# A change to a kernel

A Trainium2 kernel in Tile. Each change is traced through the code before it is run; then its result is given, and at the end why.

## The inputs

From the reference program:

~~~python
D_MODEL = 1024
BATCH = 1
SEQ = 512
DEPTH = 1
MIX_WIDTH = D_MODEL
ATTN_WIDTH = MIX_WIDTH // 2
LRU_WIDTH = MIX_WIDTH - ATTN_WIDTH
DIFF_HEAD_DIM = 64
DIFF_V_DIM = 2 * DIFF_HEAD_DIM
N_DIFF_HEADS = ATTN_WIDTH // DIFF_V_DIM
ROPE_DIM = DIFF_HEAD_DIM // 4
ROPE_THETA = 500000.0
Q_BLOCK = 128
LRU_BLOCKS = 8
LRU_BLOCK_WIDTH = LRU_WIDTH // LRU_BLOCKS
CONV_WIDTH = 4
CONV_PAD = (2, 1)
LRU_C = 8.0
N_DIRS = 2
N_KEYS = 128
N_EXPERTS = N_KEYS * N_KEYS
PEER_HEADS = 8
PEER_TOPK = 16
DIM_KEY = 128
HALF_KEY = DIM_KEY // 2
PEER_BLOCK = 128
PLE_DIM = 256
POS_OFFSET_MAX = 1024
EPS = 1e-6
Q_COLS = N_DIFF_HEADS * 2 * DIFF_HEAD_DIM
K_COLS = N_DIFF_HEADS * 2 * DIFF_HEAD_DIM
V_COLS = N_DIFF_HEADS * DIFF_V_DIM
IN_COLS = Q_COLS + K_COLS + V_COLS + 2 * LRU_WIDTH
kernel_name = "hybrid_diffattn_rglru_peer_encoder"
~~~

The reference program's inputs, by name, type and shape:

~~~text
x: float32 [1, 512, 1024]
p: float32 [1, 1, 512, 256]
positions: int32 [1, 512]
norm_mix_g: float32 [1, 1024]
w_in: float32 [1, 1024, 2560]
lambda_q1: float32 [1, 64]
lambda_k1: float32 [1, 64]
lambda_q2: float32 [1, 64]
lambda_k2: float32 [1, 64]
diff_norm_g: float32 [1, 128]
conv_w: float32 [1, 4, 512]
conv_b: float32 [1, 512]
lru_wa: float32 [1, 2, 8, 64, 64]
lru_ba: float32 [1, 2, 512]
lru_wx: float32 [1, 2, 8, 64, 64]
lru_bx: float32 [1, 2, 512]
lru_lambda: float32 [1, 2, 512]
lru_norm_g: float32 [1, 512]
w_out: float32 [1, 1024, 1024]
norm_ffn_g: float32 [1, 1024]
peer_wq: float32 [1, 1024, 1024]
peer_keys1: float32 [1, 128, 64]
peer_keys2: float32 [1, 128, 64]
peer_u: float32 [1, 16384, 1024]
peer_v: float32 [1, 16384, 1024]
norm_ple_g: float32 [1, 1024]
ple_w_gate: float32 [1, 1024, 1024]
ple_w_proj: float32 [1, 256, 1024]
final_norm_g: float32 [1024]
~~~

## The kernel

This version passes the check below. Parts that the changes do not touch are left out, as marked.

~~~python
import math
from contextlib import ExitStack
import numpy as np
import concourse.bass as bass
import concourse.tile as tile
from concourse import mybir
from concourse.masks import make_identity
from concourse._compat import with_exitstack
F32 = mybir.dt.float32
R = mybir.dt.float32r
BF = mybir.dt.bfloat16
HF = mybir.dt.float16
I32 = mybir.dt.int32
U32 = mybir.dt.uint32
AF = mybir.ActivationFunctionType
ALU = mybir.AluOpType
AX = mybir.AxisListType
PSUM = bass.MemoryType.PSUM
P = 128
D = 1024
DK = D // P
T = 512
NT = T // P
EPS = 1e-6
HEADS = 8
K = 16
ROPE_THETA = 500000.0
LAMBDA_INIT = 0.8 - 0.6 * math.exp(-0.3 * 0)
NEG = -3.0e38
ND_U, ND_V = 3, 3
TB = 16
GBUFS = 4
KEEP = 26
G_SCALE = 2.0 ** 14
RO_AT = [2, 1, 1, 1, 1, 1, 1, 0, 0, 1, 0, 0, 1, 0, 0, 1, 0, 0, 1, 1, 9]
TOP_FIRST, TOP_THEN, MAKE, SIDE_1, SIDE, BG_V, HOT_DVE, PREP, SIDE_2 = 2.2, 1.0, 0.5, 0.6, 1.2, 1.2, 4, 60, 2.1
LAST = 3
N_AT = 15, 17, 17
C_MIX, C_FFN, C_PLE, C_CW, C_CB, C_BA, C_BX, C_LAM, C_LNG, C_DNG = 0, 8, 16, 24, 40, 44, 52, 60, 68, 72
N_VEC = 73
ROW_LEN = [K // (a + 1) for a in range(K)]
ROW_START = [sum(ROW_LEN[:a]) for a in range(K)]
NCAND = sum(ROW_LEN)
@with_exitstack
def trunk(ctx, tc, x, xT, pT, pos, w_lru, w_qkv, w_out, w_q, keys, wab, w_gate, w_proj,
          vec, row, ut, u, v, out, dbg=None):
    nc = tc.nc
    const = ctx.enter_context(tc.tile_pool(name="const", bufs=1, reuse_waits="tile"))
    ident = const.tile([P, P], F32, name="ident")
    make_identity(nc, ident)
    ones = const.tile([P, P], F32, name="ones")
    nc.gpsimd.memset(ones, 1.0)
    vc = const.tile([P, N_VEC], F32, name="vc")
    nc.scalar.dma_start(vc, vec)
    warm = const.tile([P, 1], F32, name="warm")
    nc.scalar.activation(warm, ones[:, 0:1], AF.Sqrt)
    acts = [const.tile([P, 16], F32, name=f"act{i}") for i in range(2)]
    const.tile([P, 8], F32, name="pad")
    dng = const.tile([P, 1], F32, name="dng")
    nc.vector.tensor_scalar(dng, vc[:, C_DNG:C_DNG + 1], 1.0 - LAMBDA_INIT, None, op0=ALU.mult)
    h = const.tile([P, NT, D], F32, name="h")
    rstd = const.tile([P, 4, NT], F32, name="rstd")
    xn = const.tile([P, NT, D], F32, name="xn")
    def col(c):
        return vc[:, c:c + 1]
    def split(src, hi, lo, scale=None):
        nc.scalar.activation(hi, src, AF.Copy, scale=1.0 if scale is None else scale)
        if scale is None:
            return nc.vector.tensor_sub(lo, src, hi.bitcast(F32))
        else:
            return nc.vector.scalar_tensor_tensor(lo, src, scale, hi.bitcast(F32), op0=ALU.mult, op1=ALU.subtract)
    def mm3(ps, lh, ll, rh, rl, first, last):
        nc.tensor.matmul(ps, lhsT=lh, rhs=rh, start=first, stop=False)
        nc.tensor.matmul(ps, lhsT=lh, rhs=rl, start=False, stop=False)
        nc.tensor.matmul(ps, lhsT=ll, rhs=rh, start=False, stop=last)
    def rsqrt_mean(dst, ss, n):
        nc.vector.tensor_scalar(dst, ss, 1.0 / n, EPS, op0=ALU.mult, op1=ALU.add)
        nc.scalar.activation(dst, dst, AF.Sqrt)
        nc.vector.reciprocal(dst, dst)
    def bcast_rows(pool, ps, cols):
        for i, c in enumerate(cols):
            dg = pool.tile([P, P], F32, tag="diag", name="dg", bufs=2)
            nc.vector.tensor_scalar(dg, ident, c, None, op0=ALU.mult)
            nc.tensor.matmul(ps[:, i * P:(i + 1) * P], lhsT=ones, rhs=dg, start=True, stop=True)
    xp = ctx.enter_context(tc.tile_pool(name="xp", bufs=1, reuse_waits="tile"))
    e0 = ExitStack()
    psb = e0.enter_context(tc.tile_pool(name="psb", bufs=1, space=PSUM, reuse_waits="tile"))
    nx = ExitStack()
    def wq_load(hd):
        w = nw.tile([P, DK, P], F32, tag="w", name="w")
        nc.sync.dma_start(w, w_q[hd])
        wh = nw.tile([P, DK, P], R, tag="wh", name="wh")
        wl = nw.tile([P, DK, P], R, tag="wl", name="wl")
        split(w, wh, wl)
        return wh, wl
    def x_norm2(t):
        nc.scalar.activation(xn[:, t, :], h[:, t, :], AF.Square, accum_out=rstd[:, 3, t:t + 1])
        rsqrt_mean(rstd[:, 2, t:t + 1], rstd[:, 3, t:t + 1], D)
        nc.vector.scalar_tensor_tensor(xn[:, t, :], h[:, t, :], rstd[:, 2, t:t + 1], gffn, op0=ALU.mult, op1=ALU.mult)
    def x_turn(t):
        for k2 in range(2):
            pt = psb.tile([P, 4, P], F32, tag="tr", name="pt", bufs=2)
            for k in range(4):
                nc.tensor.transpose(pt[:, k, :], xn[:, t, (4 * k2 + k) * P:(4 * k2 + k + 1) * P], ident)
            split(pt, x2h[:, 4 * k2:4 * k2 + 4, t * P:(t + 1) * P], x2l[:, 4 * k2:4 * k2 + 4, t * P:(t + 1) * P])
    def q_mm(ps, wh, wl, half):
        ts = slice(0, T) if half is None else slice(half * T // 2, (half + 1) * T // 2)
        for k in range(DK):
            mm3(ps[:, ts], wh[:, k, :], wl[:, k, :], x2h[:, k, ts], x2l[:, k, ts], k == 0, k == DK - 1)
    with ExitStack() as st:
        res = st.enter_context(tc.tile_pool(name="res", bufs=1, reuse_waits="tile"))
        wk = st.enter_context(tc.tile_pool(name="wk", bufs=2, reuse_waits="tile"))
        sm_ = ExitStack()
        mm = sm_.enter_context(tc.tile_pool(name="mm", bufs=4, space=PSUM, reuse_waits="tile"))
        qk = xn
        vhl = xp.tile([P, 2, NT, T], R, tag="xa", name="vhl")
        ugz = xp.tile([P, 2, 4, T], F32, tag="xb", name="ugz")
        vh, vl, uc, gz = vhl[:, 0], vhl[:, 1], ugz[:, 0], ugz[:, 1]
        sq8 = res.tile([P, 8], F32, name="sq8")
        res.tile([P, 16], F32, name="pad")
        s1 = ExitStack()
        ga = s1.enter_context(tc.tile_pool(name="ga", bufs=1, reuse_waits="tile"))
        gates_ = [ga.tile([P, 8, T], F32, name="gates0"), xp.tile([P, 8, T], F32, tag="xd", name="gates1")]
        av = xp.tile([P, 8, T], F32, tag="xc", name="av")
        def gate(i):
            return gates_[i // 8][:, i % 8, :]
        sx = ExitStack()
        ra = sx.enter_context(tc.tile_pool(name="ra", bufs=1, side="right", reuse_waits="tile"))
        wr = sx.enter_context(tc.tile_pool(name="wr", bufs=2, side="right", reuse_waits="tile"))
        sg_ = ExitStack()
        wg = sg_.enter_context(tc.tile_pool(name="wg", bufs=2, side="right", reuse_waits="tile"))
        xgh = ra.tile([P, DK, T], R, name="xgh")
        xgl = ra.tile([P, DK, T], R, name="xgl")
        def lru_w(ct):
            w = wr.tile([P, DK, P], F32, tag="w", name="w", bufs=3)
            nc.sync.dma_start(w, w_lru[ct])
            wh = wr.tile([P, DK, P], R, tag="wh", name="wh")
            wl = wr.tile([P, DK, P], R, tag="wl", name="wl")
            split(w, wh, wl)
            return wh, wl
        def x_load(k2):
            xr = wr.tile([P, 2, T], F32, tag="w", name="xr", bufs=3)
            nc.sync.dma_start(xr, xT[2 * k2 * P:2 * (k2 + 1) * P, :].rearrange("(k p) t -> p k t", p=P))
            for kk in range(2):
                k = 2 * k2 + kk
                split(xr[:, kk, :], xgh[:, k, :], xgl[:, k, :], scale=col(C_MIX + k))
# ... lines 147 to 150 left out
        def x_norm():
            for t in range(NT):
                nc.sync.dma_start(h[:, t, :], x[t * P:(t + 1) * P, :])
                nc.scalar.activation(gates_[1][:, 4:6, :].rearrange("p a b -> p (a b)"), h[:, t, :], AF.Square,
                                     accum_out=rstd[:, 3, t:t + 1])
            rsqrt_mean(rstd[:, 0, :], rstd[:, 3, :], D)
        rb = ra.tile([P, T], F32, name="rb")
        sp = res.tile([P, 8], F32, name="sp")
        spz = res.tile([P, 8], F32, name="spz")
        spw = res.tile([P, 8], F32, name="spw")
        ncl = res.tile([P, 2, 8], F32, name="ncl")
        lam = res.tile([P, 4], F32, name="lam")
        sin = res.tile([P, NT, 8], F32, name="sin")
        cos = res.tile([P, NT, 8], F32, name="cos")
        def rates():
# ... lines 166 to 181 left out
            lamv = wk.tile([P, 4, 64], F32, name="lamv", bufs=1)
# ... lines 183 to 189 left out
        def rotary():
            posi = wk.tile([P, NT], I32, name="posi", bufs=1)
            nc.sync.dma_start(posi, pos)
            posf = wk.tile([P, NT], F32, name="posf", bufs=1)
            nc.vector.tensor_copy(posf, posi)
            invf = wk.tile([P, 8], F32, name="invf", bufs=1)
            for i in range(8):
                nc.gpsimd.memset(invf[:, i:i + 1], float(np.float32(ROPE_THETA ** (-2.0 * i / 16.0))))
            ang = wk.tile([P, NT, 8], F32, name="ang", bufs=1)
            nc.vector.tensor_tensor(ang, posf[:, :, None].to_broadcast([P, NT, 8]),
                                    invf[:, None, :].to_broadcast([P, NT, 8]), op=ALU.mult)
            rnd = wk.tile([P, NT, 8], F32, name="rnd", bufs=1)
# ... lines 202 to 216 left out
        for ct in range(8):
# ... lines 218 to 222 left out
            ps = mm.tile([P, T], F32, tag="mm", name="ps")
            for k in range(DK):
                mm3(ps, wh[:, k, :], wl[:, k, :], xgh[:, k, :], xgl[:, k, :], k == 0, k == DK - 1)
            if ct == 0:
                psr = psb.tile([P, T], F32, tag="tr", name="psr", bufs=2)
                bcast_rows(wk, psr, [rstd[:, 0, t:t + 1] for t in range(NT)])
                nc.scalar.copy(rb, psr)
            if ct < 4:
                wa = wg.tile([P, 4, P], F32, tag="wa", name="wa")
                nc.sync.dma_start(wa, wab[ct])
                wah = wg.tile([P, 4, P], R, tag="wah", name="wah")
                wal = wg.tile([P, 4, P], R, tag="wal", name="wal")
                split(wa, wah, wal)
                up = wg.tile([P, T + 64], F32, tag="up", name="up", bufs=1)
# ... lines 237 to 240 left out
                for k in range(1, 4):
                    nc.vector.scalar_tensor_tensor(uc[:, ct, :], up[:, k:k + T], col(C_CW + 4 * k + ct),
                                                   uc[:, ct, :], op0=ALU.mult, op1=ALU.add)
                uh = wg.tile([P, T], R, tag="uh", name="uh", bufs=1)
                ul = wg.tile([P, T], R, tag="ul", name="ul", bufs=1)
                split(uc[:, ct, :], uh, ul)
                for da in range(4):
                    i = da * 4 + ct
                    psg = psb.tile([P, T], F32, tag=("ro", "po")[da % 2], name="psg", bufs=1)
                    mm3(psg, wah[:, da, :], wal[:, da, :], uh, ul, True, True)
                    bias = (C_BA, C_BX)[da % 2] + (da // 2) * 4 + ct
                    nc.scalar.activation(gate(i), psg, AF.Sigmoid, bias=col(bias))
            else:
                nc.vector.tensor_mul(gz[:, ct - 4, :], ps, rb)
                if ct == 5:
# ... lines 256 to 259 left out
        def recurrence():
# ... lines 261 to 263 left out
            for dc in range(8):
# ... lines 265 to 267 left out
                tmp = wk.tile([P, T], F32, tag="tmp", name="tmp")
                nc.vector.tensor_mul(tmp, av[:, dc, :], av[:, dc, :])
                nc.vector.scalar_tensor_tensor(gate(i), tmp, 1.0, gate(i), op0=ALU.add, op1=ALU.mult)
                nc.vector.tensor_mul(gate(i + 4), gate(i + 4), uc[:, dc % 4, :])
                yield
            for dc in range(8):
# ... lines 274 to 277 left out
                if dc >= 4:
                    a_, b_, o_ = a_[:, ::-1], b_[:, ::-1], o_[:, ::-1]
                nc.vector.tensor_tensor_scan(o_, a_, b_, 0.0, op0=ALU.mult, op1=ALU.add)
                yield
            for ct in range(4):
# ... lines 283 to 286 left out
        def wo_load(k):
            if 4 <= k < 6:
                woh, wol = wo2[:, k - 4, 0, :], wo2[:, k - 4, 1, :]
            else:
                woh = wo.tile([P, D], R, tag="woh", name="woh", bufs=4)
                wol = wo.tile([P, D], R, tag="wol", name="wol", bufs=4)
            w = wo.tile([P, D], F32, tag="w", name="w", bufs=2)
            nc.sync.dma_start(w, w_out[k * P:(k + 1) * P, :])
            split(w, woh, wol)
            return woh, wol
        def rec_out():
# ... lines 298 to 300 left out
            psq = psb.tile([P, T], F32, tag="ro", name="psq", bufs=1)
# ... lines 302 to 312 left out
            for t in range(NT):
                tt = slice(t * P, (t + 1) * P)
                for n in range(2):
                    ns = slice(n * T, (n + 1) * T)
                    pso = psb.tile([P, T], F32, tag="ro", name="psb", bufs=1)
                    for k in range(4):
                        mm3(pso, rech[:, k, tt], recl[:, k, tt], wr_[k][0][:, ns], wr_[k][1][:, ns], k == 0, k == 3)
                        if k == 1:
                            yield
                    nc.vector.scalar_tensor_tensor(h[:, t, ns], pso, rstd[:, 1, t:t + 1], h[:, t, ns],
                                                   op0=ALU.mult, op1=ALU.add)
                    yield
        sg_.close()
        rg = recurrence()
        for blk in range(3):
            accs = []
            for t in range(NT):
                pst = mm.tile([P, T], F32, tag="mm", name="pst")
                accs.append(pst)
            for k2 in range(4):
                w2 = wr.tile([P, 2, T], F32, tag="w", name="w2", bufs=3)
                nc.sync.dma_start(w2, w_qkv[blk, :, 2 * k2:2 * k2 + 2, :])
                wh2 = wr.tile([P, 2, T], R, tag="wh", name="wh2")
                wl2 = wr.tile([P, 2, T], R, tag="wl", name="wl2")
                split(w2, wh2, wl2)
                for kk in range(2):
                    k = 2 * k2 + kk
                    for t in range(NT):
                        mm3(accs[t], xgh[:, k, t * P:(t + 1) * P], xgl[:, k, t * P:(t + 1) * P],
                            wh2[:, kk, :], wl2[:, kk, :], k == 0, k == DK - 1)
                for _ in range(2 if blk < 2 else 99):
                    next(rg, None)
                if blk == 2 and k2 == 0:
                    s1.close()
                    rec = xp.tile([P, 2, 4, T], R, tag="xc", name="rec")
                    wo2 = xp.tile([P, 2, 2, D], R, tag="xd", name="wo2")
                    rech, recl = rec[:, 0], rec[:, 1]
                    wo = st.enter_context(tc.tile_pool(name="wo", bufs=1, reuse_waits="tile"))
# ... lines 351 to 354 left out
            for t in range(NT):
                rs = rstd[:, 0, t:t + 1]
                if blk < 2:
                    nc.scalar.activation(qk[:, t, blk * T:(blk + 1) * T], accs[t], AF.Copy, scale=rs)
                else:
                    split(accs[t], vh[:, t, :], vl[:, t, :], scale=rs)
                if blk == 1:
                    g = qk[:, t, :].rearrange("p (g d) -> p g d", d=64)
                    x1, x2 = g[:, :, 0:8], g[:, :, 8:16]
                    cb = cos[:, t, None, :].to_broadcast([P, 16, 8])
                    sb = sin[:, t, None, :].to_broadcast([P, 16, 8])
                    rt = wk.tile([P, 4, 16, 8], F32, tag="tmp", name="rt")
                    nc.vector.tensor_mul(rt[:, 0], x1, cb)
# ... lines 368 to 374 left out
        mm = st.enter_context(tc.tile_pool(name="mm2", bufs=1, space=PSUM, reuse_waits="tile"))
        at = st.enter_context(tc.tile_pool(name="at", bufs=2, reuse_waits="tile"))
        sw = ExitStack()
        aw = sw.enter_context(tc.tile_pool(name="aw", bufs=2, side="right", reuse_waits="tile"))
        rd = res.tile([P, 4 * NT], F32, name="rd")
        s1 = res.tile([P, 4 * NT], F32, name="s1")
        hq, wT = {}, {}
        def heads(hd):
            qkh = aw.tile([P, 2, T], R, tag="qkh", name="qkh")
            qkl = aw.tile([P, 2, T], R, tag="qkl", name="qkl")
            for s in range(2):
                pt = psb.tile([P, T], F32, tag="tr", name="pt", bufs=2)
                g = s * 4 + hd
                for t in range(NT):
                    nc.tensor.transpose(pt[:, t * P:(t + 1) * P], qk[:, t, g * P:(g + 1) * P], ident)
                split(pt, qkh[:, s, :], qkl[:, s, :])
            hq[hd] = qkh, qkl
        def scores(i):
            hd, qt = divmod(i, NT)
            qkh, qkl = hq[hd]
            sm = aw.tile([P, 8], F32, tag="sm", name="sm", bufs=4)
            ps = mm.tile([P, 2, T], F32, tag="ss", name="ps", bufs=2)
            qs = slice(qt * P, (qt + 1) * P)
            for m in range(2):
                r0, r1 = m * 64, m * 64 + 64
                mm3(ps[:, m, :], qkh[r0:r1, 0, qs], qkl[r0:r1, 0, qs], qkh[r0:r1, 1, :], qkl[r0:r1, 1, :],
                    True, True)
            nc.vector.reduce_max(sm[:, 0:2], ps, axis=AX.X)
            nc.vector.tensor_scalar(sm[:, 2:4], sm[:, 0:2], -0.125, None, op0=ALU.mult)
            return sm, ps
        def exps(i, sm, ps):
            pe = aw.tile([P, 2, T], F32, tag="pe", name="pe", bufs=3)
            for m in range(2):
                nc.scalar.activation(pe[:, m, :], ps[:, m, :], AF.Exp, scale=0.125, bias=sm[:, 2 + m:3 + m],
                                     accum_out=s1[:, i:i + 1] if m == 0 else sm[:, 4:5])
            return sm, pe
        def combine(i, sm, pe):
            nc.vector.reciprocal(sm[:, 5:6], sm[:, 4:5])
            nc.vector.tensor_scalar(sm[:, 6:7], s1[:, i:i + 1], sm[:, 5:6], lam[:, 2:3], op0=ALU.mult, op1=ALU.mult)
            nc.vector.scalar_tensor_tensor(pe[:, 0, :], pe[:, 1, :], sm[:, 6:7], pe[:, 0, :],
                                           op0=ALU.mult, op1=ALU.add)
        def turn(i, pe):
            hd, qt = divmod(i, NT)
            if qt == 0:
                wTl = at.tile([P, NT, T], R, tag="wTl", name="wTl")
                wTh = at.tile([P, NT, T], R, tag="wTh", name="wTh")
                wT[hd] = wTh, wTl
            wTh, wTl = wT[hd]
            pw = psb.tile([P, NT, P], F32, tag="tr", name="pw", bufs=2)
            for kt in range(NT):
                nc.tensor.transpose(pw[:, kt, :], pe[:, 0, kt * P:(kt + 1) * P], ident)
            split(pw, wTh[:, :, qt * P:(qt + 1) * P], wTl[:, :, qt * P:(qt + 1) * P])
        oT, osq = uc, gz
        def values(hd):
            wTh, wTl = wT[hd]
            pso = psb.tile([P, T], F32, tag="po", name="pso", bufs=1)
            hs = slice(hd * P, (hd + 1) * P)
            for kt in range(NT):
                mm3(pso, vh[:, kt, hs], vl[:, kt, hs], wTh[:, kt, :], wTl[:, kt, :], kt == 0, kt == NT - 1)
            nc.scalar.activation(osq[:, hd % 2, :], pso, AF.Square)
            nc.scalar.activation(oT[:, hd, :], pso, AF.Copy, scale=dng)
        def squares(hd):
            pq = psb.tile([P, NT, 2], F32, tag="po", name="pq", bufs=1)
            for t in range(NT):
                nc.tensor.matmul(pq[:, t, :], lhsT=osq[:, hd % 2, t * P:(t + 1) * P], rhs=ones[:, 0:2],
                                 start=True, stop=True)
            nc.vector.tensor_copy(rd[:, NT * hd:NT * hd + NT], pq[:, :, 0])
        def norms(h0, h1):
            c = slice(NT * h0, NT * h1)
            nc.vector.scalar_tensor_tensor(s1[:, c], s1[:, c], EPS, s1[:, c], op0=ALU.mult, op1=ALU.mult)
            nc.vector.scalar_tensor_tensor(rd[:, c], rd[:, c], 1.0 / P, s1[:, c], op0=ALU.mult, op1=ALU.add)
            nc.scalar.activation(rd[:, c], rd[:, c], AF.Sqrt)
            nc.vector.reciprocal(rd[:, c], rd[:, c])
        def normed(hd):
            pb = psb.tile([P, T], F32, tag="tr", name="pb", bufs=2)
            bcast_rows(wk, pb, [rd[:, NT * hd + t:NT * hd + t + 1] for t in range(NT)])
            nc.vector.tensor_mul(oT[:, hd, :], oT[:, hd, :], pb)
            split(oT[:, hd, :], atth[:, hd, :], attl[:, hd, :])
        NI = HEADS // 2 * NT
        sc_, pe_, wa_ = {}, {}, []
        for i in range(-3, NI + 2):
            if i % NT == 1 and i + 3 < NI:
                heads((i + 3) // NT)
            if 0 <= i + 2 < NI:
# ... lines 459 to 465 left out
            if 0 <= i - 1 < NI:
                turn(i - 1, pe_[i - 1][1])
            if i >= 5 and i % NT == 1:
                values((i - 5) // NT)
            if i >= 5 and i % NT == 2:
                squares((i - 5) // NT)
            if i in (9, 11):
                wa_.append(wo_load(len(wa_)))
            if i == N_AT[0]:
                norms(0, 3)
            for hd in range(2):
                if i == N_AT[1 + hd]:
                    if not hd:
                        attl = at.tile([P, NT, T], R, tag="wTl", name="attl")
                        atth = at.tile([P, NT, T], R, tag="wTh", name="atth")
                    normed(hd)
        sw.close()
        nw = nx.enter_context(tc.tile_pool(name="nw", bufs=2, side="right", reuse_waits="tile"))
        gffn = nw.tile([P, D], F32, name="gffn", bufs=1)
        nc.sync.dma_start(gffn, row[:, 256:256 + D].to_broadcast([P, D]))
        for _ in ro:
            pass
# ... lines 488 to 493 left out
        def att_out(t, psa, ks):
            tt = slice(t * P, (t + 1) * P)
            for n in range(2):
                ns = slice(n * T, (n + 1) * T)
                for k in ks:
                    mm3(psa[n], atth[:, k, tt], attl[:, k, tt], wa_[k][0][:, ns], wa_[k][1][:, ns], k == 0, k == 3)
        def att_bank():
            ps = mm.tile([P, 2, T], F32, tag="ss", name="psa", bufs=2)
            return [ps[:, 0, :], ps[:, 1, :]]
# ... lines 503 to 505 left out
        banks.append([psb.tile([P, T], F32, tag=g, name="psa", bufs=1) for g in ("ro", "po")])
        wq = [wq_load(hd) for hd in range(2)]
        x2h = xp.tile([P, DK, T], R, tag="xa", name="x2h")
        x2l = xp.tile([P, DK, T], R, tag="xb", name="x2l")
        for t in range(NT):
            if t == 3:
                banks.append(att_bank())
            att_out(t, banks[t], (2, 3) if t < 2 else (0, 1, 2, 3))
            for n in range(2):
                ns = slice(n * T, (n + 1) * T)
                nc.vector.tensor_add(h[:, t, ns], h[:, t, ns], banks[t][n])
            if t:
                x_norm2(t - 1)
# ... lines 519 to 522 left out
        for hd in range(2):
            pq.append(psb.tile([P, T], F32, tag=("ro", "po")[hd], name="ps"))
            q_mm(pq[hd], *wq[hd], 0)
        x_turn(2)
        x_turn(3)
    if dbg is not None and "h1" in dbg:
        for t in range(NT):
            nc.sync.dma_start(dbg["h1"][t * P:(t + 1) * P, :], h[:, t, :])
        if "stop" in dbg:
            return
    up = ctx.enter_context(tc.tile_pool(name="up", bufs=3, reuse_waits="tile"))
    peer = ctx.enter_context(tc.tile_pool(name="peer", bufs=1, reuse_waits="tile"))
    dram = ctx.enter_context(tc.tile_pool(name="dram", bufs=1, space=bass.MemoryType.DRAM))
    NU, NV = ND_U * P, ND_V * P
    NTB = NV // TB
    gd = dram.tile([NTB, P, P * TB], F32, name="gd")
    ld = dram.tile([P, P, NU], F32, name="ld")
    qidx = peer.tile([P, NT - ND_U, P], I32, name="qidx")
    qidxv = peer.tile([P, NT - ND_V, P], I32, name="qidxv")
    qg = peer.tile([P, NT, P], F32, name="qg")
    gx = ctx.enter_context(ExitStack())
    gp = gx.enter_context(tc.tile_pool(name="gp", bufs=GBUFS, reuse_waits="tile"))
    pss = ctx.enter_context(ExitStack())
    psu = pss.enter_context(tc.tile_pool(name="psu", bufs=2, space=PSUM, side="right", reuse_waits="tile"))
    def row_load(src):
        r = up.tile([P, D], F32, tag="r", name="r", bufs=3)
        nc.sync.dma_start(r, src)
        rh = up.tile([P, D], R, tag="rh", name="rh", bufs=3)
        rl = up.tile([P, D], R, tag="rl", name="rl", bufs=3)
        pace.append(split(r, rh, rl))
        return rh, rl
    def u_mm(rh, rl, lg):
        psl = psu.tile([P, NU], F32, tag="psl", name="psl")
        for k in range(DK):
            ks = slice(k * P, (k + 1) * P)
            mm3(psl, rh[:, ks], rl[:, ks], x2h[:, k, 0:NU], x2l[:, k, 0:NU], k == 0, k == DK - 1)
        nc.scalar.activation(lg, psl, AF.Gelu_apprx_tanh)
    bp = e0.enter_context(tc.tile_pool(name="bp", bufs=1, reuse_waits="tile"))
    qh = xp.tile([P, HEADS, T], R, tag="xc", name="qh")
    ql = xp.tile([P, HEADS, T], R, tag="xd", name="ql")
    iota = bp.tile([P, P], F32, name="iota")
    nc.gpsimd.iota(iota, pattern=[[1, P]], base=0, channel_multiplier=0, allow_small_or_imprecise_dtypes=True)
    iota2 = bp.tile([P, P, 2], HF, name="iota2")
    nc.vector.tensor_copy(iota2, iota[:, :, None].to_broadcast([P, P, 2]))
    nums = bp.tile([P, K, K], HF, name="nums")
    nc.vector.tensor_copy(nums, iota[:, 0:K, None].to_broadcast([P, K, K]))
    starts = bp.tile([P, K, K], HF, name="starts")
    dstart = bp.tile([P, K, K], HF, name="dstart")
    for a in range(K):
        nc.gpsimd.memset(starts[:, a, :], float(ROW_START[a]))
        nc.gpsimd.memset(dstart[:, a, :], float(ROW_START[a] - (ROW_START[a - 1] if a else 0)))
    kh = bp.tile([P, 2 * P], R, name="kh")
    kl = bp.tile([P, 2 * P], R, name="kl")
    pgp = e0.enter_context(tc.tile_pool(name="pgp", bufs=2, space=PSUM, reuse_waits="tile"))
    kr = nw.tile([P, 2 * P], F32, name="kr", bufs=1)
    nc.sync.dma_start(kr, keys)
    split(kr, kh, kl)
    def topk(t, res):
        tt = slice(t * P, (t + 1) * P)
        v12 = bp.tile([P, 2, HEADS, K], F32, tag="v12", name="v12", bufs=1)
        i12 = bp.tile([P, 2, HEADS, K], U32, tag="i12", name="i12", bufs=1)
        for hd in range(HEADS):
            pk = psb.tile([P, 2, P], F32, tag="tr", name="pk", bufs=2)
            mm3(pk, qh[:, hd, tt], ql[:, hd, tt], kh, kl, True, True)
            sc = bp.tile([P, 2, P], F32, tag="sc", name="sc", bufs=2)
# ... lines 588 to 597 left out
        cand = bw.tile([P, HEADS, NCAND], F32, tag="cand", name="cand", bufs=1)
        a = 0
        while a < K:
            b = a + 1
            while b < K and ROW_LEN[b] == ROW_LEN[a]:
                b += 1
            n, ln = b - a, ROW_LEN[a]
            dst = cand[:, :, ROW_START[a]:ROW_START[a] + n * ln]
            if n > 1:
                dst = dst.rearrange("p h (n l) -> p h n l", l=ln)
                nc.vector.tensor_tensor(dst, v12[:, 0, :, a:b, None].to_broadcast([P, HEADS, n, ln]),
                                        v12[:, 1, :, None, 0:ln].to_broadcast([P, HEADS, n, ln]), op=ALU.add)
            else:
                nc.vector.tensor_tensor(dst, v12[:, 0, :, a:b].to_broadcast([P, HEADS, ln]),
                                        v12[:, 1, :, 0:ln], op=ALU.add)
            a = b
        yield 1.0
        tv = bw.tile([P, HEADS, K], F32, tag="tv", name="tv", bufs=1)
        tp_ = bw.tile([P, HEADS, K], U32, tag="tp", name="tp_", bufs=1)
# ... lines 617 to 626 left out
        g = qg[:, t, :].rearrange("p (h k) -> p h k", h=HEADS)
        nc.vector.tensor_tensor(g, tv, tv[:, :, 0:1].to_broadcast([P, HEADS, K]), op=ALU.subtract)
        nc.scalar.activation(g, g, AF.Exp)
        gs = bw.tile([P, HEADS, 2], F32, tag="gs", name="gs")
        nc.vector.reduce_sum(gs[:, :, 0:1], g, axis=AX.X)
        nc.vector.reciprocal(gs[:, :, 1:2], gs[:, :, 0:1])
        nc.vector.tensor_tensor(g, g, gs[:, :, 1:2].to_broadcast([P, HEADS, K]), op=ALU.mult)
        yield 0.8
        S4 = [P, HEADS, K, K]
        H3 = [P, HEADS, K]
        tph = bw.tile(H3, HF, tag="tph", name="tph", bufs=1)
        nc.vector.tensor_copy(tph, tp_)
        i1h = bw.tile(H3, HF, tag="i1h", name="i1h", bufs=1)
        nc.vector.tensor_copy(i1h, i12[:, 0])
        i2h = bw.tile(H3, HF, tag="i2h", name="i2h", bufs=1)
        nc.vector.tensor_copy(i2h, i12[:, 1])
        d1 = bw.tile(H3, HF, tag="d1", name="d1", bufs=1)
        nc.vector.tensor_copy(d1[:, :, 0:1], i1h[:, :, 0:1])
        nc.vector.tensor_sub(d1[:, :, 1:K], i1h[:, :, 1:K], i1h[:, :, 0:K - 1])
        ge, pr = (xn[:, i, :].bitcast(HF).rearrange("p (h a b) -> p h a b", h=HEADS, a=K) for i in (1, 2))
        e1 = bw.tile(H3, F32, tag="e1", name="e1")
        e2 = bw.tile(H3, F32, tag="e2", name="e2")
        bq = bw.tile(H3, F32, tag="bq", name="bq", bufs=1)
        bqh = bw.tile(H3, HF, tag="bqh", name="bqh", bufs=1)
        def spread(src):
            m = bw.tile(S4, HF, tag="sp", name="sp", bufs=1)
            nc.scalar.copy(m, src[:, :, :, None].to_broadcast(S4))
            return m
        def total(dst):
            n = K // 2
            while n > 1:
                nc.vector.tensor_add(pr[:, :, 0:n, :], pr[:, :, 0:n, :], pr[:, :, n:2 * n, :])
                n //= 2
            nc.vector.tensor_add(dst, pr[:, :, 0, :], pr[:, :, 1, :])
        def every(m):
            return m[:, None, :, :].to_broadcast(S4)
        m1 = spread(d1)
        nc.vector.tensor_tensor(ge, tph[:, :, None, :].to_broadcast(S4), every(starts), op=ALU.is_ge)
        yield 1.2
        nc.vector.tensor_tensor(pr, ge, m1, op=ALU.mult)
# ... lines 667 to 672 left out
        yield 2.6
        nc.vector.tensor_tensor(ge, bqh[:, :, None, :].to_broadcast(S4), every(nums), op=ALU.is_equal)
        yield 1.2
        nc.vector.tensor_tensor(pr, ge, m2, op=ALU.mult)
# ... lines 677 to 679 left out
        if t >= ND_U:
            nc.vector.scalar_tensor_tensor(bq, e1, 128.0, e2, op0=ALU.mult, op1=ALU.add)
            nc.vector.tensor_copy(qidx[:, t - ND_U, :], bq.rearrange("p h k -> p (h k)"))
        if t >= ND_V:
            nc.vector.scalar_tensor_tensor(bq, e2, 128.0, e1, op0=ALU.mult, op1=ALU.add)
            nc.vector.tensor_copy(qidxv[:, t - ND_V, :], bq.rearrange("p h k -> p (h k)"))
        res.append((f1, f2))
        yield 0.8
    def build(t, f1, f2):
        cols = []
        for i, src in enumerate((f1, f2, qg[:, t, :])):
            pt = psb.tile([P, P], F32, tag="tr", name="ptt", bufs=2)
            nc.tensor.transpose(pt, src, ident)
            sT = bw.tile([P, P], HF, tag=f"sT{i}", name="sT", bufs=1)
            nc.scalar.activation(sT, pt, AF.Copy, scale=G_SCALE if i == 2 else 1.0)
            cols.append(sT)
        gw = bw.tile([P, 2, P], F32, tag="gw", name="gw", bufs=1)
        nc.scalar.copy(gw[:, 0, :], cols[2])
        nc.vector.scalar_tensor_tensor(gw[:, 1, :], pt, G_SCALE, gw[:, 0, :], op0=ALU.mult, op1=ALU.subtract)
        gl = bw.tile([P, P], HF, tag="gl", name="gl", bufs=1)
# ... lines 700 to 702 left out
        def along(c, t0):
            return cols[c][:, t0:t0 + 8].rearrange("p (g i) -> p g i", i=2)[:, :, None, :].to_broadcast(S3)
        def hot(t0):
            o1 = bw.tile(S3, HF, tag="o1", name="o1")
            m2 = bw.tile(S3, HF, tag="m2", name="m2")
            for c, o in enumerate((o1, m2)):
                nc.vector.tensor_tensor(o, iota2[:, None, :, :].to_broadcast(S3), along(c, t0), op=ALU.is_equal)
            o2 = []
            for part in range(2):
                o = m2 if part else bw.tile(S3, HF, tag="o2", name="o2")
                if t0 // 8 % 2 * 2 + part < HOT_DVE:
                    nc.vector.tensor_tensor(o, m2, along(2 + part, t0), op=ALU.mult)
                else:
                    for i in range(8):
                        nc.scalar.activation(o[:, i // 2, :, i % 2], m2[:, i // 2, :, i % 2], AF.Copy,
# ... lines 718 to 722 left out
        for t0 in range(0, P, 8):
            if t0 % TB == 0:
                sg = bw.tile([P, P, TB], F32, tag="sg", name="sg")
# ... lines 726 to 728 left out
            for q in range(0, 8, 4):
                pg = pgp.tile([P, 4, P], F32, tag="pg", name="pg")
# ... lines 731 to 734 left out
                s0 = t0 % TB + q
                nc.scalar.copy(sg[:, :, s0:s0 + 4].rearrange("p j t -> p t j"), pg)
            if (t0 + 8) % TB == 0:
                nc.scalar.dma_start(gd[(t * P + t0) // TB], sg.rearrange("p j t -> p (j t)"))
            yield 1.0
    res = {t: [] for t in range(NT)}
    def tops():
        for t in list(range(NT - 1, ND_V - 1, -1)) + list(range(ND_V)):
            yield from topk(t, res[t])
    tg = tops()
    for hd in range(HEADS):
# ... lines 746 to 750 left out
        else:
            ps = psb.tile([P, T], F32, tag=("ro", "po")[hd % 2], name="ps")
            q_mm(ps, *wq[hd], None)
        split(ps, qh[:, hd, :], ql[:, hd, :])
        for _ in range(2 if hd else 0):
            next(tg)
    nx.close()
    bw = e0.enter_context(tc.tile_pool(name="bw", bufs=2, side="right", reuse_waits="tile"))
    pace, after = [], []
    def behind(ins):
        tc.add_manual_dep(ins.ins, (after or pace)[-1].ins.name,
                          mybir.DependencyInfo(mybir.DependencyClass.NoSync, mybir.DependencyReason.DATA),
                          reason="pace")
    def gather(dst, table, idx):
        g = nc.gpsimd.indirect_dma_start(out=dst, out_offset=None, in_=table,
                                         in_offset=bass.IndirectOffsetOnAxis(ap=idx, axis=0))
        tc.add_manual_dep(g.ins, pace[-1].ins.name,
                          mybir.DependencyInfo(mybir.DependencyClass.Sync, mybir.DependencyReason.DATA), reason="pace")
    def rows(items):
        got = []
        n = 0
        for i, (kind, t, k) in enumerate(items):
            while n < len(items) and n < i + GBUFS - 1:
                kd, tn, kn = items[n]
                if kd != "g":
                    rr = gp.tile([P, D], F32, tag="rr", name="rr")
                    if kd == "u":
                        gather(rr, u, qidx[:, tn - ND_U, kn:kn + 1])
                    else:
                        gather(rr, v, qidxv[:, tn - ND_V, kn:kn + 1])
                    got.append(rr)
                else:
                    got.append(None)
                n += 1
            rr = got[i]
            if kind == "u":
                act = acts[k // 16 % 2]
                behind(nc.vector.tensor_tensor_reduce(xn[:, 0, :], rr, xn[:, t, :], 1.0, 0.0, ALU.mult, ALU.add,
                                                      act[:, k % 16:k % 16 + 1]))
                yield 1.15
            elif kind == "g":
                nc.scalar.activation(act, act, AF.Gelu_apprx_tanh)
                nc.vector.tensor_mul(qg[:, t, k:k + 16], qg[:, t, k:k + 16], act)
            else:
                behind(nc.vector.scalar_tensor_tensor(h[:, t, :], rr, qg[:, t, k:k + 1], h[:, t, :],
                                                      op0=ALU.mult, op1=ALU.add))
                yield 1.15
    def u_items(t):
        return [x_ for c in range(0, P, 16) for x_ in [("u", t, k) for k in range(c, c + 16)] + [("g", t, c)]]
    def uv_items(t):
        r_ = []
        for c in range(0, P + 16, 16):
            if c < P:
                r_ += [("u", t, k) for k in range(c, c + 16)]
            if c:
                r_ += [("v", t, k) for k in range(c - 16, c)]
            if c < P:
                r_ += [("g", t, c)]
        return r_
    def builds():
        for t in range(ND_V):
            while not res[t]:
                yield None
            yield from build(t, *res[t][0])
    def rest():
        for t in range(ND_V, NT):
            while not res[t]:
                yield None
            yield from rows(uv_items(t))
    class Background:
        def __init__(self, gen):
            self.gen, self.debt, self.done = gen, 0.0, False
        def run(self, share):
            self.debt += share
            while self.debt > 0 and not self.done:
                c = next(self.gen, 0)
                if c is None:
                    self.debt = 0
                elif c == 0:
                    self.done = True
                else:
                    self.debt -= c
    top, make, side = Background(tg), Background(builds()), Background(rest())
    JC = 8
    J0 = (P - KEEP) // JC * JC
    order = [(J0 + i) % P for i in range(P)]
    feed = [ut[j].rearrange("p k e -> p (k e)") for j in range(P)] + [v[j * P:(j + 1) * P, :] for j in order]
    ahead = []
    kept = {}
    def advance():
        while feed and len(ahead) < 3:
            ahead.append(row_load(feed.pop(0)))
    def weights(c, part, vp):
        if part == 0:
            gcs.append(vp.tile([P, NTB, JC, TB], F32, tag="gc", name="gc"))
        b0, b1 = part * NTB // JC, (part + 1) * NTB // JC
        j = order[c * JC]
        nc.sync.dma_start(gcs[-1][:, b0:b1], gd[b0:b1, :, j * TB:(j + JC) * TB].rearrange("b p (j t) -> p b j t", t=TB))
    def settle():
        e0.close()
        vp_ = vx.enter_context(tc.tile_pool(name="vp", bufs=2, side="right", reuse_waits="tile"))
        wt_ = wx.enter_context(tc.tile_pool(name="wt", bufs=1, reuse_waits="tile"))
        psv = sv.enter_context(tc.tile_pool(name="psv", bufs=1, space=PSUM, reuse_waits="tile"))
        accs_ = [[psv.tile([P, T], F32, name=f"acc{t}{n}") for n in range(2)] for t in range(ND_V)]
        for part in range(JC):
            weights(0, part, vp_)
        return vp_, wt_, accs_
    vx = ctx.enter_context(ExitStack())
    wx = ctx.enter_context(ExitStack())
    sv = ctx.enter_context(ExitStack())
    vp, gcs = None, []
    for j in range(P):
        advance()
        if j < P - KEEP:
            lg = up.tile([P, NU], F32, tag="lg", name="lg")
        else:
            if j == P - KEEP:
                top.run(1e9)
            i = j - (P - KEEP)
            if i % 10 == 0:
                if i == 20:
                    if vp is None:
                        make.run(1e9)
                        vp, wt, acc = settle()
                    keep = wt.tile([P, 10, NU], F32, tag="wg2", name="keep")
                else:
                    keep = xp.tile([P, 10, NU], F32, tag=("xc", "xd")[i // 10], name="keep")
# ... lines 878 to 881 left out
        first = not res[0]
        top.run(TOP_FIRST if first else TOP_THEN)
        make.run(MAKE)
        if make.done and vp is None:
            vp, wt, acc = settle()
        side.run(SIDE_1 if first else SIDE if not make.done else SIDE_2)
    if vp is None:
        make.run(1e9)
        vp, wt, acc = settle()
    def v_prep(i):
        j = order[i]
        gj = gcs[i // JC][:, :, i % JC, :]
        lg = kept.get(j)
        if lg is None:
            lg = up.tile([P, NU], F32, tag="lg", name="lg")
            nc.sync.dma_start(lg, ld[j])
        if i + JC < P:
            weights(i // JC + 1, i % JC, vp)
        am = vp.tile([P, NTB, TB], F32, tag="am", name="am", bufs=1)
        nc.vector.tensor_mul(am, lg.rearrange("p (b t) -> p b t", t=TB), gj)
        am = am.rearrange("p b t -> p (b t)")
        ah = vp.tile([P, NV], R, tag="ah", name="ah", bufs=LAST)
        al = vp.tile([P, NV], R, tag="al", name="al", bufs=LAST)
        split(am, ah, al)
        return ah, al
    def v_mm(i, t, vh, vl, ah, al):
        tt = slice(t * P, (t + 1) * P)
        for n in range(2):
            ns = slice(n * T, (n + 1) * T)
            mm3(acc[t][n], ah[:, tt], al[:, tt], vh[:, ns], vl[:, ns], i == 0, i == P - 1)
    wg4, pp = [], []
    def late_room():
        wg4.extend([xp.tile([P, 4, D], R, tag="xc", name="wg0"), xp.tile([P, 4, D], R, tag="xd", name="wg1"),
                    wt.tile([P, 4, D], R, tag="wg2", name="wg2"), xp.tile([P, 4, D], R, tag="xb", name="wg3")])
        pp.append(xp.tile([P, NT, D], F32, tag="xa", name="pp"))
    def wg(k, lo, cs=slice(0, D)):
        return wg4[k // 4 + 2 * lo][:, k % 4, cs]
    gple, gfin = xn[:, 1, :], xn[:, 2, :]
    def prepare():
        late_room()
        nc.gpsimd.dma_start(gple, row[:, 256 + D:256 + 2 * D].to_broadcast([P, D]))
        yield 0.6
        nc.gpsimd.dma_start(gfin, row[:, 256 + 2 * D:256 + 3 * D].to_broadcast([P, D]))
        yield 0.6
        for t in range(NT):
            for n in range(2):
                ns = slice(n * T, (n + 1) * T)
                psp = psu.tile([P, T], F32, tag="psl", name="psp")
                ph, pl = wg4[0][:, 0:2, 0:T], wg4[2][:, 0:2, 0:T]
                wph, wpl = wg4[0][:, 2:4, :], wg4[2][:, 2:4, :]
                if t == 0 and n == 0:
                    for k in range(2):
                        w = gp.tile([P, D], F32, tag="rr", name="w")
                        nc.gpsimd.dma_start(w[:, 0:T], pT[k * P:(k + 1) * P, :])
                        split(w[:, 0:T], ph[:, k, :], pl[:, k, :])
                        w = gp.tile([P, D], F32, tag="rr", name="w")
                        nc.gpsimd.dma_start(w, w_proj[k * P:(k + 1) * P, :])
                        split(w, wph[:, k, :], wpl[:, k, :])
                        yield 1.8
                tt = slice(t * P, (t + 1) * P)
                for k in range(2):
                    mm3(psp, ph[:, k, tt], pl[:, k, tt], wph[:, k, ns], wpl[:, k, ns], k == 0, k == 1)
                nc.scalar.copy(pp[0][:, t, ns], psp)
                yield 0.5
        for k in range(DK):
            w = gp.tile([P, D], F32, tag="rr", name="w")
            nc.gpsimd.dma_start(w, w_gate[k * P:(k + 1) * P, :])
            split(w, wg(k, 0), wg(k, 1))
            yield 1.2
    def finish(t, room):
        sm = wt.tile([P, 8], F32, tag="sm", name="sm", bufs=4)
        cuts = [(0, T), (T, D)] if t != NT - 1 else [(0, T), (T, 3 * D // 4), (3 * D // 4, D)]
        x3 = room("x3")
        nc.scalar.activation(x3, h[:, t, :], AF.Square, accum_out=sm[:, 0:1])
        rsqrt_mean(sm[:, 1:2], sm[:, 0:1], D)
        nc.vector.scalar_tensor_tensor(x3, h[:, t, :], sm[:, 1:2], gple, op0=ALU.mult, op1=ALU.mult)
        yield 1.5
        x3h, x3l = room("hl")
        for k2 in range(2):
            pt = room("turn")
            for k in range(4):
                nc.tensor.transpose(pt[:, k, :], x3[:, (4 * k2 + k) * P:(4 * k2 + k + 1) * P], ident)
            last = split(pt, x3h[:, 4 * k2:4 * k2 + 4, :], x3l[:, 4 * k2:4 * k2 + 4, :])
            yield 0.7
        after.append(last)
        sg = room("sg")
        nq = len(cuts)
        for q, (c0, c1) in enumerate(cuts):
            ns = slice(c0, c1)
            psg = room("gate")[:, 0:c1 - c0]
            for k in range(DK):
                mm3(psg, x3h[:, k, :], x3l[:, k, :], wg(k, 0, ns), wg(k, 1, ns), k == 0, k == DK - 1)
            nc.scalar.activation(sg[:, ns], psg, AF.Sigmoid)
            nc.vector.tensor_mul(sg[:, ns], sg[:, ns], pp[0][:, t, ns])
            nc.vector.tensor_add(h[:, t, ns], h[:, t, ns], sg[:, ns])
            if q == nq - 1:
                nc.scalar.activation(sm[:, 0:1], psg[:, 0:1], AF.Sqrt, scale=0.0)
            nc.scalar.activation(sg[:, ns], h[:, t, ns], AF.Square, accum_out=sm[:, 2 + q:3 + q])
            yield 1.2
        if nq > 1:
            nc.vector.reduce_sum(sm[:, 2:3], sm[:, 2:2 + nq], axis=AX.X)
        rsqrt_mean(sm[:, 1:2], sm[:, 2:3], D)
        for ns in (slice(0, T), slice(T, D)):
            nc.vector.scalar_tensor_tensor(sg[:, ns], h[:, t, ns], sm[:, 1:2], gfin[:, ns], op0=ALU.mult, op1=ALU.mult)
            nc.sync.dma_start(out[t * P:(t + 1) * P, ns], sg[:, ns])
        yield 1.5
    gens = {}
    bg = Background(side.gen)
    prep = Background(prepare())
    advance()
    vn = [v_prep(0)]
    for i in range(P - LAST + 1):
        advance()
        if i + 1 < P:
            vn.append(v_prep(i + 1))
        if i == P - LAST:
            break
        rhl, ahl = ahead.pop(0), vn.pop(0)
        for t in range(ND_V):
            v_mm(i, t, *rhl, *ahl)
        if i >= PREP and not prep.done:
            prep.run(BG_V)
        else:
            bg.run(BG_V)
    for i in range(P - LAST + 2, P):
        vn.append(v_prep(i))
    prep.run(1e9)
    def places(t):
        def room(what):
            if what in ("turn", "gate"):
                pool, tag = (psu, "psl") if t >= ND_V or (t == 0 and what == "turn") else (pst, "pt")
                return pool.tile([P, 4, P] if what == "turn" else [P, T], F32, tag=tag, name=what)
            if what == "hl" and t == 0:
                hl = vp.tile([P, 2, DK, P], R, tag="gc", name="hl")
                return hl[:, 0], hl[:, 1]
            if what == "hl":
                two = ((up, "rh"), (up, "rl")) if t < ND_V else ((gp, "rr"), (gp, "rr"))
                return [pool.tile([P, DK, P], R, tag=tag, name=what) for pool, tag in two]
            pool, tag = (gp, "rr") if t >= ND_V else (up, "r" if what == "x3" else ("rh", "rl", "r")[t])
            return pool.tile([P, D], F32, tag=tag, name=what)
        return room
    def go(t, n):
        if t not in gens:
            gens[t] = finish(t, places(t))
        for _ in range(n):
            next(gens[t], None)
    for t in range(ND_V):
        for i in range(P - LAST, P):
            v_mm(i, t, *ahead[i - P + LAST], *vn[i - P + LAST])
        for n in range(2):
            ns = slice(n * T, (n + 1) * T)
            nc.vector.scalar_tensor_tensor(h[:, t, ns], acc[t][n], 1.0 / G_SCALE, h[:, t, ns], op0=ALU.mult, op1=ALU.add)
        if t == 0:
            go(0, 3)
        bg.run(LAST * BG_V / ND_V)
    sv.close()
    pst = ctx.enter_context(tc.tile_pool(name="pst", bufs=6, space=PSUM, reuse_waits="tile"))
# ... lines 1039 to 1048 left out
def layout(i):
    c = np.ascontiguousarray
    def f(name):
        return np.asarray(i[name])
# ... lines 1053 to 1065 left out
    def pc(a):
        return a.reshape(-1, P).T
    vec = np.concatenate([
        pc(f("norm_mix_g")[0]), pc(f("norm_ffn_g")[0]), pc(f("norm_ple_g")[0]),
        pc(f("conv_w")[0]), pc(f("conv_b")[0]), pc(f("lru_ba")[0]), pc(f("lru_bx")[0]),
        pc(f("lru_lambda")[0]), pc(f("lru_norm_g")[0]), pc(f("diff_norm_g")[0])], axis=1)
    row = np.concatenate([f("lambda_q1")[0], f("lambda_k1")[0], f("lambda_q2")[0], f("lambda_k2")[0],
                          f("norm_ffn_g")[0], f("norm_ple_g")[0], f("final_norm_g")])[None]
    return {
# ... lines 1075 to 1086 left out
        "vec": c(vec),
        "row": c(row),
        "ut": c(f("peer_u")[0].reshape(P, P, DK, P).transpose(1, 3, 2, 0)),
        "u": c(f("peer_u")[0]),
        "v": c(f("peer_v")[0].reshape(P, P, D).transpose(1, 0, 2).reshape(P * P, D)),
    }
def kernel(**inputs):
# ... lines 1094 to 1097 left out
    for name, a in layout(inputs).items():
        arrays[f"in_{name}_dram"] = a
        args.append(nc.dram_tensor(f"in_{name}_dram", a.shape, mybir.dt.from_np(a.dtype), kind="ExternalInput").ap())
    args.append(nc.dram_tensor("out_0_dram", (T, D), F32, kind="ExternalOutput").ap())
# ... lines 1102 to 1106 left out
~~~

## The check

Each version is built for the chip and then run in the instruction-level simulator with its race detector on. The run must end, and the outputs must be finite and agree with the reference within bounds. A version can fail by a data race, a semaphore race, a deadlock, NaN or inf, wrong values, a read of memory that it has not written, or a refusal by the build. The simulator fills memory that was never written with NaN and refuses most reads of bytes that still belong to an earlier tile. Tile gives a tile its slot at its first write; tiles of one tag take their slots in the order in which the code first writes them, while other ready work may be reordered; a deadlock over slots is found when the kernel is built.

## Change 1, to the kernel above

~~~diff
--- before.py
+++ after.py
@@ -770,10 +770,15 @@
         got = []
         n = 0
         for i, (kind, t, k) in enumerate(items):
-            while n < len(items) and n < i + GBUFS - 1:
+            extra = [0, 1, 2] if top.done else [0]
+            while n < len(items) and n < i + GBUFS + len(extra) - 1:
                 kd, tn, kn = items[n]
                 if kd != "g":
-                    rr = gp.tile([P, D], F32, tag="rr", name="rr")
+                    turn_ = len(got) % (GBUFS + len(extra)) - GBUFS
+                    if turn_ >= 0:
+                        rr = xn[:, extra[turn_], :]
+                    else:
+                        rr = gp.tile([P, D], F32, tag="rr", name="rr")
                     if kd == "u":
                         gather(rr, u, qidx[:, tn - ND_U, kn:kn + 1])
                     else:
@@ -785,7 +790,7 @@
             rr = got[i]
             if kind == "u":
                 act = acts[k // 16 % 2]
-                behind(nc.vector.tensor_tensor_reduce(xn[:, 0, :], rr, xn[:, t, :], 1.0, 0.0, ALU.mult, ALU.add,
+                behind(nc.vector.tensor_tensor_reduce(rr, rr, xn[:, t, :], 1.0, 0.0, ALU.mult, ALU.add,
                                                       act[:, k % 16:k % 16 + 1]))
                 yield 1.15
             elif kind == "g":
@@ -916,12 +921,14 @@
         pp.append(xp.tile([P, NT, D], F32, tag="xa", name="pp"))
     def wg(k, lo, cs=slice(0, D)):
         return wg4[k // 4 + 2 * lo][:, k % 4, cs]
-    gple, gfin = xn[:, 1, :], xn[:, 2, :]
+    gains = []
+    def load_gains():
+        both = vp.tile([P, 2, D], F32, tag="gc", name="gains")
+        gains.extend([both[:, 0, :], both[:, 1, :]])
+        for i in range(2):
+            nc.sync.dma_start(gains[i], row[:, 256 + (i + 1) * D:256 + (i + 2) * D].to_broadcast([P, D]))
     def prepare():
         late_room()
-        nc.gpsimd.dma_start(gple, row[:, 256 + D:256 + 2 * D].to_broadcast([P, D]))
-        yield 0.6
-        nc.gpsimd.dma_start(gfin, row[:, 256 + 2 * D:256 + 3 * D].to_broadcast([P, D]))
         yield 0.6
         for t in range(NT):
             for n in range(2):
@@ -954,7 +961,7 @@
         x3 = room("x3")
         nc.scalar.activation(x3, h[:, t, :], AF.Square, accum_out=sm[:, 0:1])
         rsqrt_mean(sm[:, 1:2], sm[:, 0:1], D)
-        nc.vector.scalar_tensor_tensor(x3, h[:, t, :], sm[:, 1:2], gple, op0=ALU.mult, op1=ALU.mult)
+        nc.vector.scalar_tensor_tensor(x3, h[:, t, :], sm[:, 1:2], gains[0], op0=ALU.mult, op1=ALU.mult)
         yield 1.5
         x3h, x3l = room("hl")
         for k2 in range(2):
@@ -982,7 +989,7 @@
             nc.vector.reduce_sum(sm[:, 2:3], sm[:, 2:2 + nq], axis=AX.X)
         rsqrt_mean(sm[:, 1:2], sm[:, 2:3], D)
         for ns in (slice(0, T), slice(T, D)):
-            nc.vector.scalar_tensor_tensor(sg[:, ns], h[:, t, ns], sm[:, 1:2], gfin[:, ns], op0=ALU.mult, op1=ALU.mult)
+            nc.vector.scalar_tensor_tensor(sg[:, ns], h[:, t, ns], sm[:, 1:2], gains[1][:, ns], op0=ALU.mult, op1=ALU.mult)
             nc.sync.dma_start(out[t * P:(t + 1) * P, ns], sg[:, ns])
         yield 1.5
     gens = {}
@@ -994,6 +1001,8 @@
         advance()
         if i + 1 < P:
             vn.append(v_prep(i + 1))
+        if i == P - JC:
+            load_gains()
         if i == P - LAST:
             break
         rhl, ahl = ahead.pop(0), vn.pop(0)
~~~

### Trace

1. The hunks in order.
   - `rows`: `extra` is `[0]`, or `[0, 1, 2]` once `top.done`. The look-ahead becomes `i + GBUFS + len(extra) - 1`, and some gathers land in `xn[:, 0..2, :]` instead of a `gp` tile of tag "rr".
   - The `tensor_tensor_reduce` writes its product over `rr`, no longer into `xn[:, 0, :]`.
   - `gple` and `gfin` leave `xn[:, 1]` and `xn[:, 2]`. A new `load_gains` takes a `vp` tile of tag "gc", [P, 2, D], and fills it by two `nc.sync` DMAs. The two Pool DMAs and one `yield 0.6` go.
   - `finish` reads `gains[0]` and `gains[1]`.
   - The V loop calls `load_gains()` at `i == P - JC`, which is 120.

2. The product over `rr`. Output and `in0` are the same bytes at the same step, and the other input is `xn[:, t, :]`. `rest` runs `range(ND_V, NT)`, so t is only 3 and `xn[:, 3]` is never a landing row. A "u" row has no later reader, since the "v" items gather their own rows from `v`. A two-source Vector operation does not use the split-half port mode that the Trainium skill warns about for overlapping operands (VectorE: DVE Perf Modes), and here the overlap is exact. Closed.

3. Who else owns `xn[:, 0..2]`? `x_turn(3)` has read the normalised rows into `x2h` and `x2l` before `rows` exists. In `topk`, `ge, pr` are views of `xn[:, i, :]` for `i in (1, 2)`. `tops` goes 3, 0, 1, 2, so `rows` begins after tile 3 with three selections still to come. During that time `extra` is `[0]`, and row 0 is no view of `topk`. Rows 1 and 2 come in only when `top.done`, which `run` sets after the generator is exhausted, so every `ge`/`pr` instruction already precedes those gathers in program order and Tile orders the reuse. The gains no longer live there either, which matters because side work runs on into the end of the V phase.

4. First trips with `extra = [0]`, modulus 5, bound `i + 4`. At i=0, items 0 to 3 give `turn_` = -4 to -1, four `gp` tiles. At i=1 item 4 gives 0, so `xn[:, 0]`. At i=2 item 5 takes a `gp` slot again, that of item 0, already read. Item 9 is gathered at i=6, after trip 4 read row 0. A "g" item appends `None`, so `len(got)` equals n and only lowers the load. Four items live in five places: no clash.

5. Steady state with modulus 7 and bound `i + 6`. At trip i, items i to i+5 are live. Item n uses `xn` row 0, 1 or 2 when n % 7 is 4, 5 or 6. The next user of a row is n+7, gathered at trip n+2, after the read in trip n. Six consecutive items hold at most four residues 0 to 3, so at most four `gp` tiles are live. The last trips only shrink the window.

6. The trip where `extra` grows. Does a row gathered under modulus 5 get overwritten under modulus 7 before its read? Before that trip items i to i+2 are live. The trip gathers i+3 to i+5, and later trips add one each. Row 0 holds item m with m % 5 = 4, and a new item m' with m' % 7 = 4 takes it.
   - Example i=30: m candidates 30 to 32 have none at 4 mod 5, so no clash.
   - Example i=58: live items 58, 59, 60 include 59 on row 0. New items 61 to 63 and then 64 are at 5, 6, 0 and 1 mod 7, so no clash.
   - Example i=52: 54 is on row 0, and new items 55 to 59 have residues 6, 0, 1, 2, 3, so no clash.
   - Example i=37: 39 is on row 0, and item 39 is followed by 40 to 44, residues 5, 6, 0, 1, 2, so no clash.
   - Example i=43: 44 is on row 0, and 46 is at 4 mod 7. Its gather is written before trip 44 reads row 0, so item 44 would see another row.

   In all, 12 of 35 residue pairs clash. Tile would keep the written order, so the outcome would be wrong values, not a race.

7. Which trip is it? It depends on the cost yields of `topk`, and `topk` is partly left out (lines 588 to 597, 617 to 626, 667 to 672, 677 to 679). The printed lines give shares of 2.2 and 1.0 for `top` and 0.6 and 1.2 for `side`, but not the sum that `top` must spend. The trip cannot be fixed from the page. This stays open, with the clash a minority of cases.

8. Slots of "rr" at the change. Up to six `gp` tiles can be asked for at once with four slots. A blocked gather waits for the Vector read of an older item. That read needs its own earlier gather, the pace split and older items' work on `act`, `qg` and `h`, none of which needs the blocked gather. No cycle.

9. `prepare` shares "rr". At i = 60 of the V phase rows are still outstanding, now at most four in `gp` instead of fewer. Were all four slots held, the first `w` would wait for a read that comes later in the code. That read is paced by `row_load` splits, which need `up` slots freed by `v_mm`. `v_mm` uses `acc`, `ah` and `al`, none of which `prepare` holds, and the projection matmuls use the separate "psl" banks. The scheduler may place the ready reads ahead, so no closed loop appears.

10. The gains in "gc". Two slots hold 24·8·16·4 = 12288 bytes each, and the new tile needs 8192, so the tag does not grow. Chunk 15 is written by `weights(15, part)` in `v_prep(112..119)`. At i=120 the code has issued `v_prep(121)`, so chunk 14, last read in `v_prep(119)`, gives its slot to `gains`. Next of the tag is `hl` for t=0, which takes chunk 15's slot after `v_prep(127)`. That call stands before `go(0, 3)`. After it nothing asks for "gc", so gains may live to the end.

11. Reads of the gains. `load_gains` runs before the break at 125, and the first `finish` starts after the loop. Both halves are filled by DMA before use, and `vp` is set by `settle` earlier. The broadcast source is the form used for `gffn`. The offsets 256 + D and 256 + 2D match the layout of `row`. `top` is defined before the generator first runs. Lines 1039 to 1048 are not printed.

12. Weighing. Ownership of rows 1 and 2 closes by `top.done`, the steady rotations close by count, and the "gc" order closes by `v_prep(127)` standing before `go(0, 3)`. The riskiest new access is the gather into `xn[:, 0, :]` when the modulus changes from 5 to 7. No printed line excludes a clash, but only about a third of the alignments produce one, and that would show as wrong values. The likelier forecast is a pass.

Verdict before the run: it passes the check (chance of passing: 64 in 100).

### Result

The version passed the check. It also gave the right result on a Trainium2 chip.

## Why change 1 passed

A near version deadlocked:

~~~text
DeadlockException: Deadlock detected!
Tile hl_14552 (needed by I-14558, InstActivation from kernel.py::67) is waiting for a slot of tag 'gc' of pool 'vp' (bufs=2); all of that tag's slots are held by gains_14333, gains_14334.
Tile rr_14745 (needed by I-14748, InstDMACopy from kernel.py::765) is waiting for a slot of tag 'rr' (without tag= or offset=, a tile's tag is its name) of pool 'gp' (bufs=4); all of that tag's slots are held by rr_14498, rr_14729, rr_14735, rr_14740.
If the tiles on a line above must be live at the same time, raise bufs= for their tag or give some of them another tag.
  line 1110, in kernel: with tile.TileContext(nc) as tc:
~~~

From that version to this one:

~~~diff
--- before.py
+++ after.py
@@ -924,5 +924,6 @@
     gains = []
     def load_gains():
-        gains.extend(vp.tile([P, 2, D], F32, tag="gc", name="gains")[:, i, :] for i in range(2))
+        both = vp.tile([P, 2, D], F32, tag="gc", name="gains")
+        gains.extend([both[:, 0, :], both[:, 1, :]])
         for i in range(2):
             nc.sync.dma_start(gains[i], row[:, 256 + (i + 1) * D:256 + (i + 2) * D].to_broadcast([P, D]))
~~~

The easiest place to break was tag "gc" of `vp`, which has `bufs=2`. After chunk 15, two more tiles ask for it: the gains and the `hl` of tile 0. The gains are read in every `finish`, so their slot is held to the end. `both = vp.tile([P, 2, D], F32, tag="gc", name="gains")` takes one slot for both vectors. It gets chunk 14's slot, last read in `v_prep(119)`. `hl` then gets chunk 15's, last read in `v_prep(127)`, which the code writes before `go(0, 3)`.

The near version called `vp.tile(...)` inside the `for i in range(2)` expression, so it made two tiles. Its message says so: hl_14552 waits and "all of that tag's slots are held by gains_14333, gains_14334". `finish` for tile 0 needs `hl` before it can read `gains[1]`, so that slot does not come free; the other is still wanted by the `finish` calls of later tiles, which read `gains[0]`. The rr_14745 line likely follows: once `after.append(last)` is reached, `behind` ties row reads to the split that fills `hl`, so the "rr" slots are not released.

The rule comes from the code (`bufs=2`) and the message: a tile read at the end holds its slot until then. The gathers into `xn[:, 1]` and `xn[:, 2]` stay safe because `extra` admits them only when `top.done`.

The trace in hindsight. The forecast was right. Step 10 decided it: one gains tile of 8192 bytes inside a 12288-byte slot, then `hl` in chunk 15's slot. The near version's message supports that count of two slots. Step 6's count recomputes: 3 + 4 + 5 = 12 of 35 alignments of moduli 5 and 7 clash on row 0, an upper figure since "g" items take no row. Step 7 rested on left-out `topk` yields, so the pass was partly a guess. The result makes a clash unlikely without printing the trip; other alignments were not run. The passing build settles the slot doubts of steps 8 and 9.

To carry over. When long-lived constants move into a rotating tag, count the tile() calls, not only the bytes, and check that a slot remains for the other tiles of that tag written before their last read.
